# A change to a kernel

A Trainium2 kernel in Tile. Each change is traced through the code before it is run; then its result is given, and at the end why.

## The reference

~~~python
import numpy as np
def setup_inputs():
    m, k, n = 4096, 4096, 4096
    return {
        "a": np.random.randn(m, k).astype(np.float32),
        "b": np.random.randn(k, n).astype(np.float32),
        "bias": np.random.randn(n).astype(np.float32),
    }
def reference(a: np.ndarray, b: np.ndarray, bias: np.ndarray) -> np.ndarray:
    return np.tanh(np.matmul(a, b) + bias)
import numpy as _np_drawn
_drawn = setup_inputs
def setup_inputs():
    _np_drawn.random.seed(43460892)
    return _drawn()
~~~

## The kernel

This version passes the check below. Parts that the changes do not touch are left out, as marked.

~~~python
from contextlib import ExitStack
import concourse.bass as bass
import concourse.tile as tile
from concourse import mybir
from concourse._compat import with_exitstack
from concourse.bass import ds
P = 128
QP = 32
NB = 512
NCW = 2 * NB
T = 16
TB = 4
TP = T // 2
PLAIN = 3
WARM = 8
fp32 = mybir.dt.float32
fp16 = mybir.dt.float16
bf16 = mybir.dt.bfloat16
ADD = mybir.AluOpType.add
SUB = mybir.AluOpType.subtract
MUL = mybir.AluOpType.mult
TANH = mybir.ActivationFunctionType.Tanh
COPY = mybir.ActivationFunctionType.Copy
PRODUCTS = {
    0: ("m2", "s2", "b11"),
    2: ("m5", "s5", "b22"),
    4: ("m3", "a11", "d3"),
    5: ("m1", "s1", "d1"),
    6: ("m4", "a22", "d4"),
    8: ("m6", "s6", "e6"),
    10: ("m7", "s7", "e7"),
}
SLOTS = 7
LEAD = 3
BEHIND = {"m7": 9}, {"m4": 3}
ONE_BASE, ONES = 5, 3
ONE_AT = {"m3": 4, "m1": 6, "m4": 4}
ONE_FROM = SLOTS * ONE_BASE - 1
FIRST = {0: 6, 2: 0, 4: 4, 5: 5, 6: 2, 8: 8, 10: 10}
LAST = (ds(0, 384), ds(384, 128))
TWICE = (1, 2, 3)
TWO = {"m3": ("a11", "d3", "c", 0), "m4": ("a22", "d4", "d", 1), "m6": ("s6", "e6", "w", None),
       "m2": ("s2", "b11", "z", None), "m5": ("s5", "b22", "d", None), "m7": ("s7", "e7", "d", None)}
FOUR = ((0, 0), "t1", (1, 0), "t2", "t3", (1, 1), "t4")
ADDED = {c: {("m2", "t3"): (-12, -10), ("m6", "t3"): (2, 5)} for c in TWICE}
STAGED = {c: (-8, -6, -4, 1, 4, 7) for c in TWICE}
ASIDE = {1: (-13, -11, -9, 1, 3, 6), 2: (-13, -11, -9, 1, 3, 6), 3: (-12, -7, -10, -2, 6, 4)}
SAVED = {1: (-7, -5, 8, 10), 2: (-7, -5, 8, 10)}
LATER = (4, -3, 5, -1), (3, -3, 4, -1)
SPARED = (0, 1)
S6_AT = 2
AWAY = {"m5": -14, "m7": -3}
FORMED = (10, 11, 12, 13), (15, 16, 17, 18)
AHEAD = (), ("a21", "a11")
KEPT_AT = {
    ("m5", "t1"): -7, ("m5", "t3"): -6, ("m5", "t2"): -3, ("m5", "t4"): -2,
    ("m7", "t1"): -4, ("m7", "t2"): 0, ("m7", "t3"): 3, ("m7", "t4"): 1,
}
FOURS = {1: 2, 2: 2, 3: 2}
CAST = [(2, blk, i, i) for i in range(2) for blk in (2, 3)]
CAST += [(3, blk, *half) for half in ((0, 1), (1, 0), (0, 0), (1, 1)) for blk in range(2)]
AHEAD_OF = [SLOTS * 5 + 3 * i for i in range(16)]
CASTING = {1: (-12, -12, -11, -11, 12, 13, 15, 17), 2: (-12, -12, -11, -11, 12, 13, 15, 17)}
CASTING_AT = {"first": (0, 1, 2, 9), "middle": (2, 9)}
BACK = {
    1: {
        ("e6", 0): 6, ("e6", 1): 7, ("m7", "t3"): 7, ("guest", "a21"): 8, ("guest", "a12"): 10,
        ("b11", 0): 10, ("b11", 1): 10, ("b11", 2): 10, ("b11", 3): 10,
        ("m5", "t3"): 10, ("nat", 0): 11, ("nat", 1): 11, ("m3", "t3"): 11, ("m4", "t3"): 14,
    },
    2: {
        ("e6", 0): 6, ("e6", 1): 7, ("m7", "t3"): 7, ("b11", 0): 10, ("b11", 1): 10, ("b11", 2): 10, ("b11", 3): 10,
        ("m5", "t3"): 10, ("m3", "t3"): 16, ("m4", "t3"): 17,
        ("b12", 0): 18, ("b12", 1): 18, ("b21", 0): 19, ("b21", 1): 19,
    },
}
OVER_FOUR = {"t3": (0, 1)}
HALF = (ds(0, NB // 2), ds(NB // 2, NB // 2))
QUADS = ("a11", "a12", "a21", "a22")
SUMS = {
    "s2": ("a21", "a22", SUB), "s5": ("a12", "a11", SUB), "s1": ("a22", "a11", SUB),
    "s6": ("s2", "s1", ADD), "s7": ("s1", "s5", SUB),
}
ORDER = "ABCCBAABCCBAABCCBAABCCBA"
ROWS = {"A": (0, 1), "B": (2, 3), "C": (4, 5)}
CTILES = (("e7_2", "e6_2"), ("e7_3", "e6_3"))
# ... lines 87 to 94 left out
):
    nc = tc.nc
    M, K = a.shape
    K2, N = b.shape
    assert (M, K, K2, N) == (4096, 4096, 4096, 4096)
    NC = N // NCW
    NP = M // (2 * P)
    KQ = K // 4
    singles = ctx.enter_context(tc.tile_pool(name="singles", bufs=1))
    bops = ctx.enter_context(tc.tile_pool(name="bops", bufs=1))
    quads = ctx.enter_context(tc.tile_pool(name="quads", bufs=2))
    sums = ctx.enter_context(tc.tile_pool(name="sums", bufs=2))
    spare = ctx.enter_context(tc.tile_pool(name="spare", bufs=1))
    wide = ctx.enter_context(tc.tile_pool(name="wide", bufs=8))
    temps = ctx.enter_context(tc.tile_pool(name="temps", bufs=2))
    outs = ctx.enter_context(tc.tile_pool(name="outs", bufs=3))
    halves = ctx.enter_context(tc.tile_pool(name="halves", bufs=1))
    psum = ctx.enter_context(tc.tile_pool(name="psum", bufs=1, space=bass.MemoryType.PSUM))
    dram = ctx.enter_context(tc.tile_pool(name="dram", bufs=1, space=bass.MemoryType.DRAM))
    ctx.enter_context(tc.manual_schedule())
    def tt(out_, in0, in1, op):
        nc.vector.tensor_tensor(out=out_, in0=in0, in1=in1, op=op)
    zeros = singles.tile([P, NB // 2], fp16, name="zeros")
    idle = bops.tile([P, NB], fp16, name="idle", tag="d4_3")
    ident = singles.tile([P, P], fp16, name="ident")
    scratch = [dram.tile([P, 4, T, P], fp16, name=f"scratch_{i}") for i in range(NP)]
    def bank(n, s, what):
        two = items[n][2] is not None
        if what == "w":
            return banks[5 + 2 * (n % 2)]
        if what == "z":
            return banks[4 + 2 * (n % 2) + (s if two else 0)]
        return banks[(0 if what == "d" else 2) + (s if two else n % 2)]
# ... lines 128 to 141 left out
    for c in TWICE:
        alone = [
            n for n, item in enumerate(items)
            if item[0] == c and item[2] is None and (c > 1 or item[1][0] in early)
        ]
        alone = alone[: len(alone) // 2 * 2]
        firsts[alone[0]] = c
        begins[c], ends_with[c] = alone[FOURS[c]], alone[-1] + 1
        partner.update(zip(alone[: FOURS[c] : 2], alone[1 : FOURS[c] : 2]))
    second = {v: k for k, v in partner.items()}
    ones = {n: n + 1 for n in range(ONE_BASE, ONE_BASE + 2 * ONES, 2)}
    behind_one = {v: k for k, v in ones.items()}
    twos = {*partner, *second}
    fours = {n for c in FOURS for n in range(begins[c], ends_with[c])}
    guests = {(ends_with[1], "a12"), (ends_with[1], "a21")}
    def beginning(n):
        return begins.get(items[n][0], len(items))
    def order_of(n):
        if n < LEAD:
            return [(pos, PRODUCTS[FIRST[pos]]) for pos in PRODUCTS]
        if n in ones:
            return sorted((ONE_AT.get(p[0], pos), p) for pos, p in PRODUCTS.items() if p[0] != "m3")
        if n in behind_one:
            return [(pos, p) for pos, p in PRODUCTS.items() if p[0] != "m3"]
        moved = {ends_with[1]: BEHIND[0], ends_with[1] + 1: BEHIND[1]}.get(n, {})
        return sorted((moved.get(p[0], pos), p) for pos, p in PRODUCTS.items())
    def again(n):
        return items[n][3]
    def stays(n):
        return n + 2 < len(items) and items[n + 2][3]
    def natural(n):
        c, pairs, part, _ = items[n]
        return not again(n) and (c == 0 or (c == 1 and pairs[0] not in early))
    def kept(n):
        c, pairs, part, _ = items[n]
        return natural(n) and (c == 1 or pairs[0] in early)
    nat, aset = {}, {}
    def load_nat(n, r, parts=(0, 1)):
        c, pairs, part, _ = items[n]
        for u in parts:
            if n < LEAD:
                tl = wide.tile([P, 4, KQ // 2], fp16, name="nat", tag="wide")
# ... lines 184 to 189 left out
            elif part is None:
                pool, tag = (quads, ("a21", "a12")[u]) if n - 2 in fours and not r else (wide, "wide")
                tl = pool.tile([P, 2, KQ], fp16, name="nat", tag=tag)
                for q in (0, 2, 1, 3):
# ... lines 194 to 198 left out
            else:
                tl = wide.tile([P, 4, KQ // 2], fp16, name="nat", tag="wide")
                for q in (0, 2, 1, 3):
# ... lines 202 to 205 left out
                    )
            nat[n, r, u] = tl
    def quad(n, name):
        if name not in aset[n]:
            pool, tag = (wide, "wide") if (n, name) in guests else (quads, name)
            aset[n][name] = pool.tile([P, T, P], fp16, name=name, tag=tag)
        return aset[n][name]
# ... lines 213 to 225 left out
    def turn(n, name, u):
        c, pairs, part, _ = items[n]
        r, h = int(name[1]) - 1, int(name[2]) - 1
        src = nat[n, r, u].rearrange("P mb (b h k) -> P mb b h k", h=2, k=TB * QP)[:, :, :, h, :]
        if part is None and n >= LEAD:
            dst = quad(n, name)[:, :, ds(u * 2 * QP, 2 * QP)]
        else:
            dst = quad(n, name)[:, ds(u * TP, TP), :]
        transpose(dst, src, h == 0 and not part and not (u and n < LEAD))
    def stored(n, name):
        c, pairs, part, _ = items[n]
        i = QUADS.index(name)
        if part is None:
            return [(quad(n, name), scratch[pairs[0]][:, i, :, :])]
        return [
            (quad(n, name)[:, ds(s * TP, TP), :], scratch[p][:, i, ds(part * TP, TP), :])
            for s, p in enumerate(pairs)
        ]
    def keep(n, name):
        if kept(n):
            for here, there in stored(n, name):
                nc.sync.dma_start(out=there, in_=here)
    def fetch(n, name, queue=nc.sync):
        for here, there in stored(n, name):
            queue.dma_start(out=here, in_=there)
    def get(n, name):
        if not natural(n):
            fetch(n, name)
    turns = [0]
    early_fetch = set()
    def new_sum(shape, dt, name, n=None):
        pool = sums
        if n is None or not (n in fours or items[n][0] in FOURS and (not again(n) or items[n][2] in SPARED) and n < beginning(n)):
            turns[0] += 1
            pool = spare if turns[0] % 3 == 0 or n in range(2, ONE_BASE + 2 * ONES) else sums
        return pool.tile(shape, dt, name=name, tag="sum")
    def by_four(x):
        return x if len(x.shape) == 4 else x.rearrange("p (a b) m -> p a b m", b=TB)
    def asum(n, name, half=None):
        s = aset[n]
        over = {"s2": "a21", "s5": "a12", "s6": "a21", "s7": "a12"}.get(name)
        if name == "s1" and n in fours:
            over = "a11"
        if name in ("s2", "s5"):
            s[name] = s[over]
            if not natural(n):
                return
        elif over is None or stays(n):
            s[name] = new_sum([P, T, P], fp16, name, n)
        else:
            s[name] = s[over]
        x, y, op = SUMS[name]
        if len(s[name].shape) == 4:
            tt(s[name], by_four(s[x]), by_four(s[y]), op)
            return
        ts_ = ds(0, T) if half is None else ds(half * TP, TP)
        tt(s[name][:, ts_], s[x][:, ts_], s[y][:, ts_], op)
    bop, raw = {}, {}
    side = bops.tile([P, TB, NCW], fp16, name="side", tag="side")
    def new_bop(name, blk):
        if blk == 0 and name in ("b11", "e6"):
            bop[name, blk] = side[:, :, ds(0 if name == "b11" else NB, NB)]
        else:
            bop[name, blk] = bops.tile([P, TB, NB], fp16, name=f"{name}_{blk}", tag=f"{name}_{blk}")
        return bop[name, blk]
    cast = {}
    def cast_b(c, blk, h, j):
        to = dram.tile([P, TB, NB], fp16, name=f"cast_{c}_{blk}_{h}_{j}")
        for i in range(4):
            load_b(to, c, blk, h, j, quarters=(i,))
            if i == 3:
                cast[c, blk, h, j] = to
            yield
    def load_b(dst, c, blk, h, j, nt=TB, queue=nc.gpsimd, quarters=(0, 2, 1, 3)):
# ... lines 300 to 303 left out
        off = b.offset + (2 * blk + h) * TB * QP * N + c * NCW + j * NB
        dx, dt = (1, QP) if h or blk else (TB, 1)
        for t in range(0, TB, nt):
            for q in quarters:
# ... lines 308 to 312 left out
    def load_raw(name, c, blk, queue=nc.gpsimd):
        raw[name, blk] = wide.tile([P, TB, NB], fp16, name=name, tag="wide")
        nt = TB // 2 if c == 2 and name == "b21" else TB
        load_b(raw[name, blk], c, blk, *((0, 1) if name == "b12" else (1, 0)), nt, queue)
    def load_op(name, c, blk):
        queue = nc.sync if c == 2 else nc.gpsimd
        load_b(new_bop(name, blk), c, blk, *((0, 0) if name == "b11" else (1, 1)), queue=queue)
    def bsum(name, blk):
        x, y, op = {
            "d3": ("b12", "b22", ADD), "d1": ("b11", "b22", SUB), "d4": ("b11", "b21", ADD),
            "e6": ("b11", "b12", ADD), "e7": ("b21", "b22", ADD),
        }[name]
        x, y = (bop[i, blk] if (i, blk) in bop else raw[i, blk] for i in (x, y))
        tt(new_bop(name, blk), x, y, op)
    bias_bc = singles.tile([P, NCW], fp32, name="bias_bc")
    def load_bias(c):
        nb = NB if c == NC - 1 else NCW
        for n0 in range(0, NCW, nb):
            src = bias[ds(c * NCW + n0, nb)]
            nc.sync.dma_start(
                out=bias_bc[:, ds(n0, nb)],
                in_=bass.AP(tensor=src.tensor, offset=src.offset, ap=[[0, P], *src.ap]),
            )
    def bias_parts():
        x = bops.tile([2 * QP, 2, NB], fp32, name="x", tag="d1_1")
        parts = bops.tile([2 * QP, 3, NB], bf16, name="parts", tag="d4_1")
        pick = bops.tile([2 * QP, 2, P], bf16, name="pick", tag="e6_1")
        nc.vector.memset(idle, 0.0)
        nc.vector.memset(ident, 1.0)
        nc.vector.memset(x[:, 0], 0.0)
        nc.sync.dma_start(out=x[::QP, 0], in_=bias[:NCW].rearrange("(j n) -> j n", n=NB))
        nc.vector.memset(pick, 0.0)
        for j in range(2):
            nc.vector.memset(pick[ds(j * QP, 1), j], 1.0)
        return x, parts, pick
    def split_bias(i, x, parts, pick):
        if i == 0:
            nc.vector.tensor_scalar(
                out=parts[:, 0], in0=x[:, 0], scalar1=3e38, scalar2=-3e38,
                op0=mybir.AluOpType.min, op1=mybir.AluOpType.max,
            )
            tt(x[:, 1], x[:, 0], parts[:, 0], SUB)
        else:
            nc.vector.tensor_copy(parts[:, 1], x[:, 1])
            tt(parts[:, 2], x[:, 1], parts[:, 1], SUB)
    def spread_bias(x, parts, pick):
        ps = [psum.tile([P, NB], fp32, name="spread", tag=f"ps_{4 + j}") for j in range(2)]
        for i in range(3):
            for j in range(2):
                nc.tensor.matmul(ps[j], pick[:, j], parts[:, i], start=i == 0, stop=i == 2)
        for j in range(2):
            nc.scalar.copy(bias_bc[:, ds(j * NB, NB)], ps[j])
# ... lines 365 to 367 left out
        st = state[n, 0]
# ... lines 369 to 406 left out
    def store(o, pair, r, c, j):
        nc.sync.dma_start(
            out=out[ds((2 * pair + r) * P, P), ds(c * NCW + j * NB, NB)], in_=o
        )
    def new_out():
        return outs.tile([P, NB], fp32, name="o", tag="o")
    def result(src, *where, o=None):
        if o is None:
            o = new_out()
        nc.scalar.activation(o, src, TANH)
        store(o, *where)
    def after(n, s, what, st):
# ... lines 419 to 421 left out
        if what == "m2":
# ... lines 423 to 425 left out
            if n in second:
                st["ds"] = temps.tile([P, NB], fp32, name="ds", tag="ds")
# ... lines 428 to 430 left out
            st["s"] = temps.tile([P, NB], fp32, name="s", tag="sc")
            tt(st["s"], st["z"], add12, SUB)
        elif what == "m5":
            st["c"] = bank(n, s, "c")
            if n in twos or n in ones or n in behind_one:
                tt(st["s"], st["z"], st["s"], SUB)
                if n in second or n in behind_one:
                    twice_after(n, "m3")
            else:
                tt(st["c"], st["z"], st["s"], SUB)
        elif what == "m3":
            if last:
                st["cs"] = temps.tile([P, NB], fp32, name="cs", tag="sc")
                nc.scalar.copy(st["cs"], st["c"])
                if not first:
                    tt(st["cs"], st["cs"], asides[pair][2], ADD)
                result(st["c"], pair, 0, c, 1)
            else:
                asides[pair] = [
                    tl[:, i]
                    for tl in (wide.tile([P, 2, NB], fp32, name="aside", tag="wide") for _ in range(2))
                    for i in range(2)
                ]
                nc.scalar.copy(asides[pair][1], st["c"])
        elif what == "m1":
            if last:
                st["v"] = bank(n, s, "v")
                if n in partner or n in ones:
                    twice_four(n, "m3", 2)
                if n < len(items) - 1:
                    tt(st["v"], st["cs"], st["z"], SUB)
                else:
                    st["w"] = bank(n - 1, s, "z")
                    for to, half in ((st["v"], LAST[0]), (st["w"], LAST[1])):
                        tt(to[:, half], st["cs"][:, half], st["z"][:, half], SUB)
            else:
                st["v"] = bank(n, s, "v")
                nc.scalar.activation(st["v"], st["z"], COPY, scale=-1.0)
        elif what == "m4":
            if last:
                st["ds"] = temps.tile([P, NB], fp32, name="ds", tag="ds")
# ... lines 472 to 475 left out
            else:
                nc.scalar.copy(asides[pair][0], st["d"])
        elif what == "m6":
            if last:
                result(st["v"], pair, 1, c, 1)
            else:
                nc.scalar.copy(asides[pair][2], st["v"])
        else:
# ... lines 484 to 490 left out
            else:
                nc.scalar.activation(asides[pair][3], st["z"], COPY, scale=-1.0)
    lefts, rights, away = [], {}, {}
    def new_right(what, *names):
        for name in names:
            rights[what, name] = wide.tile([P, TP, NB // 2], fp16, name="g", tag="wide")
    def new_lefts():
        lefts[:] = [
            tl[:, ds(i * TP, TP)]
            for tl in (wide.tile([P, T, P], fp16, name="h", tag="wide") for _ in range(2))
            for i in range(2)
        ]
    def quarter(what, r, j, i):
        return bop[TWO[what][1], 2 * r + i][:, :, HALF[j]]
    def part_of(form, i):
        return form[i] if isinstance(form, list) else form[:, ds(i * TB, TB)]
    def four_right(what, name, to, made=None):
        for i in range(2):
            here = part_of(to, i)
            of = part_of(made, i) if made is not None else None
            if name == "t1":
                tt(here, quarter(what, 0, 1, i), quarter(what, 0, 0, i), SUB)
            elif name == "t2":
                tt(here, of, quarter(what, 1, 1, i), ADD)
            elif name == "t3":
                tt(here, quarter(what, 0, 1, i), quarter(what, 1, 1, i), ADD)
            else:
                tt(here, quarter(what, 1, 0, i), of, SUB)
    def kept_form(what, name):
        if name == "t3":
            four_right(what, name, [quarter(what, 0, 1, i) for i in range(2)])
        else:
            four_right(what, name, rights[what, name], rights.get((what, {"t2": "t1", "t4": "t2"}.get(name))))
    def move(what, c, out_, *names, queue=nc.gpsimd):
        for name, (r, j) in OVER_FOUR.items():
            if names and name not in names:
                continue
            if out_:
                away[what, c, name] = dram.tile([P, TP, NB // 2], fp16, name=f"away_{what}_{c}_{name}")
            for i in range(2):
                there = away[what, c, name][:, ds(i * TB, TB)]
                here = quarter(what, r, j, i)
                (nc.sync if out_ else queue).dma_start(*(there, here) if out_ else (here, there))
    def new_one(name):
        pool, tag = (wide, "wide") if name == "t4" else (sums, "sum")
        rights["m3", name] = pool.tile([P, TP, NB // 2], fp16, name="one", tag=tag)
    def end_ones():
        rights.clear()
        del lefts[:]
        owner.clear()
        placed.clear()
        move("m3", 0, False)
    def twice_after(n, what):
        c, (pair,), part, _ = items[n]
        st = state[n, 0]
        if what == "m3":
            st["cs"] = temps.tile([P, NB], fp32, name="cs", tag="sc")
            tt(st["cs"], st["c"], st["s"], ADD)
            result(st["cs"], pair, 0, c, 1)
        else:
            tt(st["ds"], st["ds"], st["d"], ADD)
            result(st["ds"], pair, 1, c, 0)
    forms, queue = {}, []
    staged = {}
    def new_form(what, name):
        forms[what, name] = dram.tile(
            [P, TP, NB // 2], fp16, name=f"form_{what}_{(*FOUR, (0, 1)).index(name)}"
        )
    def put_four(what, name):
# ... lines 560 to 566 left out
        if name in ("t1", "t3"):
            staged.clear()
            staged[what, name] = spare.tile([P, TP, NB // 2], fp16, name="stage", tag="sum")
            four_right(what, name, staged[what, name])
        else:
            made = staged.pop((what, {"t2": "t1", "t4": "t2"}[name]))
            pool = sums if name == "t2" else spare
            staged[what, name] = pool.tile([P, TP, NB // 2], fp16, name="stage", tag="sum")
            four_right(what, name, staged[what, name], made)
        nc.gpsimd.dma_start(out=forms[what, name], in_=staged[what, name])
    def put_sum(what, name, add):
        if not add:
            new_form(what, name)
        x, y = (0, 1), (1, 1)
        for i in range(2):
            nc.gpsimd.dma_start(
                out=forms[what, name][:, ds(i * TB, TB)], in_=quarter(what, *(y if add else x), i),
                accum_op=ADD if add else mybir.AluOpType.bypass,
            )
    corners = {}
    def put_corner(name, blk):
        corners[name, blk] = dram.tile([P, TB, NB // 2], fp16, name=f"corner_{name}_{blk}")
        nc.gpsimd.dma_start(out=corners[name, blk], in_=bop[name, blk][:, :, HALF[1]])
    def bring_block(name, blk, queue=nc.gpsimd):
        what = {"b11": "m2", "e6": "m6"}[name]
        r, i = divmod(blk, 2)
        to = new_bop(name, blk)
        for j in range(2):
            there = corners[name, blk] if (r, j) == (0, 1) else forms[what, (r, j)][:, ds(i * TB, TB)]
            queue.dma_start(out=to[:, :, HALF[j]], in_=there)
    owner = {}
    free, held, placed, left_count, homes, returned = [], {}, {}, [0], {}, []
    def pull_four():
        if queue and free:
            what, name = queue.pop(0)
            tag = held[what, name] = free.pop(0)
            pool = spare if tag == "sum" else bops
            rights[what, name] = pool.tile([P, TP, NB // 2], fp16, name="form", tag=tag)
            nc.gpsimd.dma_start(out=rights[what, name], in_=forms[what, name])
    def let_go(what, name):
        tag = held.pop((what, name))
        if returned and not queue and tag != "sum":
            name, blk = tag[:-2], int(tag[-1])
            if (name, blk) not in BACK[returned[0]]:
                bring_block(name, blk)
        else:
            free.append(tag)
        pull_four()
    def half_of(n, what, h):
        return by_four(aset[n][TWO[what][0]])[:, ds(h * TP // TB, TP // TB)]
    def place_for(n, what, name):
        first = {"v3": "v1", "v4": "v2"}.get(name)
        if first and n in fours:
            k = next(i for i in range(4) if owner.get(i) == (what, first))
        else:
            k = left_count[0] % 4
            left_count[0] += 1
        owner[k] = what, name
        placed[what, name] = lefts[k]
        return lefts[k]
    def left(n, what, name):
        of = {"v2": "v1", "v4": "v2"}.get(name)
        if of:
            assert (what, of) in owner.values()
            of = by_four(placed[what, of])
        place = by_four(place_for(n, what, name))
        if name == "v1":
            tt(place, half_of(n + 1, what, 0), half_of(n + 1, what, 1), SUB)
        elif name == "v2":
            tt(place, half_of(n, what, 0), of, SUB)
        elif name == "v3":
            tt(place, half_of(n + 1, what, 0), half_of(n, what, 0), SUB)
        else:
            tt(place, half_of(n, what, 1), of, SUB)
    def pair_of(n, what):
        return [bank(i, 0, homes.get(what, TWO[what][2])) for i in (n, n + 1)]
    def between(n, what):
        if n not in fours:
            return bank(n, 0, "w")[:, HALF[TWO[what][3]]]
        i, where, half = {
            "m4": (n, "w", 0), "m3": (n + 1, "w", 0), "m2": (n, "w", 1), "m5": (n + 1, "w", 1),
            "m6": (n, "c", 0), "m7": (n + 1, "c", 0),
        }[what]
        return bank(i, 0, where)[:, HALF[half]]
# ... lines 651 to 664 left out
    def third(src, spread=False):
        if spread:
            x = new_out()[:, ds(0, NB // 2)]
        else:
            x = halves.tile([P, NB // 2], fp32, name="x", tag="x")
        nc.scalar.copy(x, src)
        return x
    thirds = {}
    def group0(n, what):
        p, q = pair_of(n, what)
        multiply(n, what, p[:, HALF[0]], (0, 0), (0, 0))
        nc.scalar.copy(p[:, HALF[1]], p[:, HALF[0]])
        multiply(n, what, between(n, what), "v1", "t1")
    def group1(n, what, spread=False):
        p, q = pair_of(n, what)
        multiply(n, what, p[:, HALF[0]], (0, 1), (1, 0))
        multiply(n, what, p[:, HALF[1]], "v2", "t2")
        nc.scalar.copy(q[:, HALF[0]], p[:, HALF[1]])
        x = thirds[what] = third(between(n, what), spread)
        return (
            lambda: tt(p[:, HALF[1]], p[:, HALF[1]], x, ADD),
            lambda: tt(q[:, HALF[1]], q[:, HALF[0]], x, ADD),
        )
    def single(n, what, *numbers):
        p, q = pair_of(n, what)
        for i in numbers:
            if i == 3:
                multiply(n, what, p[:, HALF[1]], "v4", (1, 1))
            else:
                multiply(n, what, q[:, HALF[0]], *(("v3", "t3") if i == 7 else ((1, 1), "t4")))
    adds = {}
    def twice_four(n, what, group):
        if group == 0:
            group0(n, what)
# ... lines 699 to 709 left out
    def four_clear(n, what):
        seed(n, TWO[what][2], 0)
        seed(n, "w", TWO[what][3])
    def whole(n, left_, right, parts=None, anew=False, steps=range(T)):
        at = by_four(aset[n][left_])
        for to, half in parts or ((bank(n, 0, "z"), ds(0, NB)),):
            for t in steps:
                nc.tensor.matmul(
                    to[:, half], at[:, t // TB, t % TB], bop[right, t // TB][:, t % TB, half],
                    start=anew and t == 0, stop=t == T - 1, skip_group_check=True,
                )
    def resident(what, name):
        if what == "m7" and name in ("t1", "t2"):
            j = ("t1", "t2").index(name)
            rights[what, name] = [side[:, :, ds(j * NB + i * NB // 2, NB // 2)] for i in range(2)]
        elif name != "t3":
            pool, tag = {
                ("m7", "t4"): (bops, "e6_1"), ("m5", "t4"): (spare, "sum"),
            }.get((what, name), (sums, "sum"))
            rights[what, name] = pool.tile([P, TP, NB // 2], fp16, name="form", tag=tag)
        kept_form(what, name)
    def resident_at(k):
        for form, at in KEPT_AT.items():
            if at == k:
                resident(*form)
    def seed(n, where, half):
        nc.scalar.copy(bank(n, 0, where)[:, HALF[half]], zeros)
    def give_back(c, step):
        for (name, part), at in BACK[c].items():
# ... lines 739 to 750 left out
    def four(n):
# ... lines 752 to 757 left out
        st = {i: state.setdefault((i, 0), {}) for i in (p, q)}
        def forms_at(k):
            if first:
                resident_at(k)
        def step(k):
            if leave:
                give_back(c, k)
            elif not last and k in CASTING_AT["first" if first else "middle"]:
                cast_on()
        def one_whole(what, i, steps=range(T)):
            _, left_, right = next(v for v in PRODUCTS.values() if v[0] == what)
            at = "w" if what == "m6" else "z"
            whole(i, left_, right, ((bank(i, 0, at), ds(0, NB)),), what == "m6", steps)
        def store_half(o, i, r, j, queue):
            queue.dma_start(
                out=out[ds((2 * pair[i] + r) * P, P), ds(c * NCW + r * NB + HALF[j].start, HALF[j].size)],
                in_=o[:, HALF[j]],
            )
        def end(name, i, r, j):
            nc.scalar.activation(st[i][name], st[i][name], TANH)
            store(st[i][name], pair[i], r, c, j)
        def take_d(i):
            st[i]["ds"] = temps.tile([P, NB], fp32, name="ds", tag="ds")
            tt(st[i]["ds"], bank(i, 0, "d"), bias_bc[:, :NB], ADD)
        def take_c(i):
            st[i]["s"] = temps.tile([P, NB], fp32, name="s", tag="sc")
            tt(st[i]["s"], bank(i, 0, "c"), bias_bc[:, NB:], ADD)
        def take_m2(i):
            tt(st[i]["ds"], st[i]["ds"], bank(i, 0, "z"), ADD)
            result(st[i]["ds"], pair[i], 1, c, 0, o=place("m2", i))
        def place(what, i):
            if not leave:
                return new_out()
            if i == p:
                st[p][what] = wide.tile([P, 2, NB], fp32, name="o", tag="wide")
            return st[p][what][:, i - p]
        def take_m5(i):
            st[i]["o"] = place("m5", i)
            tt(st[i]["o"], st[i]["s"], bank(i, 0, "d"), ADD)
            end("o", i, 0, 1)
        def less_m5(i):
            tt(st[i]["ds"], st[i]["ds"], bank(i, 0, "d"), SUB)
        def take_m1(i):
            tt(st[i]["s"], st[i]["s"], bank(i, 0, "z"), SUB)
        def take_m6(i, anew=False, later=False):
            tt(st[i]["s"], st[i]["s"], bank(i, 0, "w"), ADD)
            if anew:
                seed(i, "w", 0)
            if leave and natural(m + 1):
                result(st[i]["s"], pair[i], 1, c, 1)
            elif later:
                left_over.append(lambda: end("s", i, 1, 1))
            else:
                end("s", i, 1, 1)
        def take_m7(i, anew=False, later=False):
            tt(st[i]["ds"], st[i]["ds"], bank(i, 0, "z" if leave else "d"), SUB)
            if anew:
                seed(i, "d", 0)
            if later:
                left_over.append(lambda: end("ds", i, 0, 0))
            else:
                end("ds", i, 0, 0)
        def less_m1(i):
            tt(st[i]["ds"], st[i]["ds"], bank(i, 0, "z"), SUB)
# ... lines 822 to 983 left out
            def take(what, i, half, src):
                name, at, op, scale, r = ends[what]
                tt(st[i][name][:, half], st[i][name][:, half], src, op)
# ... lines 987 to 1028 left out
    def take_d(n):
        st = state[n, 0]
        st["ds"] = temps.tile([P, NB], fp32, name="ds", tag="ds")
        nc.scalar.copy(st["ds"], st["d"])
    STAGES = [(w, f) for w in ("m2", "m6") for f in ("t1", "t2", "t4", "t3")]
# ... lines 1034 to 1038 left out
        for stage, slots in added.items():
            for add, at in enumerate(slots):
                at_slot(s0 + at, put_sum, *stage, add)
        for at, stage in zip(
            STAGED[c] + ASIDE[c],
            [i for i in STAGES if i not in added] + [(w, f) for w in ("m2", "m6") for f in ((0, 0), (1, 0), (1, 1))],
        ):
            at_slot(s0 + at, put_four, *stage)
        for at, (name, blk) in zip(SAVED.get(c, ()), (("b11", 0), ("b11", 1), ("e6", 0), ("e6", 1))):
# ... lines 1048 to 1053 left out
        def slot(at):
            for f, args in work.pop(SLOTS * p + at, ()):
                if f in (put_four, put_sum, put_corner, cast_on):
                    f(*args)
# ... lines 1058 to 1111 left out
    def lead_bias(n):
        nc.scalar.copy(bank(n, 0, "d"), bias_bc[:, :NB])
    def set_aside(st):
        st["zs"] = temps.tile([P, NB], fp32, name="zs", tag="sc")
        nc.scalar.copy(st["zs"], st["z"])
    def lead_add(n):
        c, (pair,), part, _ = items[n]
        st = state[n, 0]
        if n == 0:
            set_aside(st)
        tt(st["d"], st["d"], st["zs"], ADD)
        st["ds"] = temps.tile([P, NB], fp32, name="ds", tag="ds")
        nc.scalar.copy(st["ds"], st["d"])
    def lead_after(n, what, st):
# ... lines 1126 to 1131 left out
        elif what == "m3":
            st["cs"] = temps.tile([P, NB], fp32, name="cs", tag="sc")
            nc.scalar.copy(st["cs"], st["c"])
            result(st["d"], pair, 1, c, 0)
        elif what == "m1":
            st["v"] = st["c"]
            tt(st["v"], st["cs"], st["w"], SUB)
        elif what == "m5":
            o = new_out()
            tt(o, st["cs"], st["z"], ADD)
            nc.scalar.activation(o, o, TANH)
            store(o, pair, 0, c, 1)
            tt(st["ds"], st["ds"], st["z"], SUB)
        elif what == "m6":
            result(st["v"], pair, 1, c, 1)
        elif what == "m7":
# ... lines 1148 to 1152 left out
    def at_slot(slot, f, *args):
        work.setdefault(slot, []).append((f, args))
    def prepare(n):
        s0 = SLOTS * (n - 1)
        part = items[n][2]
        if again(n):
            at_slot(s0, lambda: aset[n].update((i, aset[n - 2][i]) for i in QUADS))
        elif natural(n):
            loads = {0: (-5, -4), 1: (4, 5), 2: (6, 7)}.get(n, (s0 - 7, s0 - 4))
            for r in (1, 0):
                at_slot(loads[r if n in behind_one else 1 - r], load_nat, n, r)
                if n == 1 and r:
                    at_slot(loads[0], store_ends, "A")
            turns = {
                0: (("a22", (-2, -1)), ("a21", (-2, -1)), ("a11", (3, 3)), ("a12", (3, 4))),
                1: (("a22", (5, 6)), ("a21", (5, 6)), ("a11", (8, 9)), ("a12", (8, 9))),
# ... lines 1169 to 1172 left out
            }.items()])
            if n in behind_one:
                turns = [(i, (s0 + x, s0 + y)) for i, (x, y) in (
                    ("a11", (0, 1)), ("a22", (2, 2)), ("a21", (3, 3)), ("a12", (4, 5)),
                )]
            if n == 4 and n not in behind_one:
                turns[0] = "a22", (s0 + 1, s0 + 1)
            if n - 3 in fours and part is not None:
                turns[0] = "a22", (s0 + 1, s0 + 2)
            if n - 2 in fours:
                turns = [("a22", (3, 3)), ("a21", (4, 4)), ("a11", (5, 8)), ("a12", (6, 8))]
                turns = [(i, (s0 + x, s0 + y)) for i, (x, y) in turns]
            for name, at in turns:
                at_slot(at[0], turn, n, name, 0)
            for name, at in turns:
                at_slot(at[1], turn, n, name, 1)
                if n == 0 and name == "a22":
# ... lines 1190 to 1192 left out
        else:
# ... lines 1194 to 1197 left out
            ):
                if part == 1 and n - 2 in fours and name != "a12":
                    continue
                if name == "a12" and n - 2 not in twos and n > LEAD + 1 and n - 2 not in fours:
                    early_fetch.add(n)
                elif name != "a12" or n - 2 not in twos:
                    at_slot(s0 + at, fetch, n, name)
        late = stays(n)
        end_ = n == len(items) - 1
        sums_at = {"s2": 4, "s5": 6, "s1": 9}
        sums_at["s6"] = 12 if late else 13 if end_ else 10
        sums_at["s7"] = 15 if late else 12 if end_ else 13
        if n == 0:
            at_slot(-1, asum, n, "s2", 1)
            at_slot(-1, keep, n, "a21")
            sums_at = {"s1": 10, "s5": 11, "s6": 12, "s7": 14}
        elif n == 1:
            sums_at = {"s2": 6, "s1": 10, "s5": 10, "s6": 13, "s7": 15}
        elif n == 2:
            sums_at = {"s2": 6, "s1": 8, "s5": 10, "s6": 12, "s7": 14}
        elif n == 3:
            sums_at["s2"] = 3
        elif n - 2 in partner:
            sums_at["s2"] = 3
        if natural(n) and n - 2 in fours:
            sums_at["s2"], sums_at["s5"] = 5, 8
        if n - 2 in twos and n not in twos and part is None:
            sums_at["s5"] = 8
        for name, at in sums_at.items():
            at_slot(s0 + at, asum, n, name)
            if natural(n) and name in ("s2", "s5") and not stays(n):
                at_slot(s0 + at, keep, n, "a21" if name == "s2" else "a12")
        if natural(n) and stays(n):
            for at, name in zip(LATER[part], ("a22", "a21", "a11", "a12")):
                at_slot(SLOTS * (n + 2) + at, keep, n, name)
        if n < LEAD:
            at_slot(s0 + 11, lead_add, n)
            if n:
                at_slot(s0 + 4, lead_bias, n)
    def change(c, part, n):
        s0 = SLOTS * n
        blks = (2 * part, 2 * part + 1)
        for i, blk in enumerate(blks):
# ... lines 1241 to 1243 left out
            at_slot(s0 + (8 if part else -2), load_raw, "b21", c, blk)
            s1 = s0 + 2 * part + i
            at_slot(s1 + 8, bsum, "d3", blk)
            at_slot(s1 + 9, bsum, "e6", blk)
            at_slot(s1 + 11, bsum, "d1", blk)
            at_slot(s1 + 12, bsum, "d4", blk)
            at_slot(s1 + 13, bsum, "e7", blk)
    mb = {}
    def opening_b(i, *js):
        for j in js or (0, 1):
            name = f"b{i % 2 + 1}{j + 1}"
            if i % 2 == j:
                load_op(name, 0, i // 2)
            else:
                load_raw(name, 0, i // 2)
    def right(kt, j):
        i, t = divmod(kt, TB)
        name = f"b{i % 2 + 1}{j + 1}"
        return (bop if i % 2 == j else raw)[name, i // 2][:, t, :]
    def down(m, j, k0, k1, fresh=False, stop=False):
        for kt in range(k0, k1):
            nc.tensor.matmul(
                mb[m % 4, j], aq[m, kt // T][:, kt % T, :], right(kt, j),
                start=fresh and kt == k0, stop=stop and kt == k1 - 1, skip_group_check=True,
            )
    aq = {}
    for h in range(2):
        for m in range(4):
            aq[m, h] = quads.tile([P, T, P], fp16, name=f"o{QUADS[m]}", tag=QUADS[m])
        for m in ROWS["C"]:
            aq[m, h] = bops.tile([P, T, P], fp16, name="ao", tag=CTILES[h][m - 4])
    rest = [(temps, "sc"), (temps, "ds"), (outs, "o"), (temps, "sc"), (temps, "ds"), (outs, "o"), (outs, "o")]
    taken = [0]
    def narrow(name):
        pool, tag = rest[taken[0] % len(rest)]
        taken[0] += 1
        return pool.tile([P, NB], fp32, name=name, tag=tag)
    spill = {}
    def put_aside(m, j):
        spill[m, j] = narrow("spill")
        nc.scalar.copy(spill[m, j], mb[m % 4, j])
    def bring_back(m, j):
        nc.scalar.copy(mb[m % 4, j], spill.pop((m, j)))
    def add_bias(m, aside):
        for j in range(2):
            to = spill[m, j] if aside else mb[m, j]
            tt(to, to, bias_bc[:, ds(j * NB, NB)], ADD)
    landed = {}
    def land(key, m, k0, nk, nrow=2):
        tl = new_sum([P, 4 * nrow, nk * QP], fp16, "land")
        for q in (0, 2, 1, 3):
            src = a[ds(m * P, nrow * P), ds(q * KQ + k0 * QP, nk * QP)]
            nc.gpsimd.dma_start(
                out=tl[ds(q * QP, QP)], in_=src.rearrange("(mb p) k -> p mb k", p=QP)
            )
        landed[key] = (tl, m, k0, nk)
    def turn_in(key, rows, k0=None, nk=None):
        tl, m0, l0, ln = landed[key]
        k0, nk = (l0, ln) if k0 is None else (k0, nk)
        for m in rows:
            src = tl[:, ds(4 * (m - m0), 4), ds((k0 - l0) * QP, nk * QP)]
            transpose(
                aq[m, k0 // T][:, ds(k0 % T, nk), :],
                src.rearrange("P mb (b k) -> P mb b k", k=min(nk, TB) * QP), k0 == 0,
            )
    def fill(n, w):
        ps = psum.tile([P, NB], fp32, name="warm", tag="ps_3")
        for i in range(n):
            nc.tensor.matmul(
                ps[:, ds(0, w)], idle[:, :P], idle[:, :w], start=i == 0, stop=i == n - 1
            )
    first = new_sum([P, 4, 4, TB * QP], fp16, "first")
    coarse = [bops.tile([P, 4, TB * QP], fp32, name="coarse", tag=t) for t in ("d3_1", "d3_2")]
    def load_first(m, queue, out_):
        src = a[ds(m * P, P), :].rearrange("p (q k) -> p q k", q=4)[:, :, ds(0, TB * QP)]
        queue.dma_start(out=out_, in_=src)
# ... lines 1320 to 1341 left out
    def turn_first(m, copy):
        if m < 2:
            copy(first[:, m], coarse[m])
        if m == 0:
            split_bias(0, *bias_tiles)
        tp = psum.tile([P, TB, P], fp16, name="tp", tag=f"ps_{4 + m}")
        for t in range(TB):
            nc.tensor.transpose(tp[:, t, :], first[:, m, :].rearrange("P q (x t) -> P t (q x)", t=TB)[:, t], ident)
        for t in range(0, TB, 2):
            copy(aq[m, 0][:, ds(t, 2), :], tp[:, ds(t, 2), :])
# ... lines 1352 to 1363 left out
    for m in range(4):
        for j in range(2):
            mb[m, j] = psum.tile([P, NB], fp32, name=f"ps_{2 * m + j}", tag=f"ps_{2 * m + j}")
    banks = [mb[i] for i in ((3, 0), (0, 0), (2, 1), (1, 0), (2, 0), (0, 1), (3, 1), (1, 1))]
    ends = {}
    def end(m, j):
        if m in ROWS["C"]:
            if m not in ends:
                ends[m] = wide.tile([P, 2, NB], fp32, name="ends", tag="wide")
            o = ends[m][:, j]
        else:
            ends[m, j] = o = narrow("o") if m in ROWS["B"] or (m, j) == (0, 1) else new_out()
        nc.scalar.activation(o, mb[m % 4, j], TANH)
    def store_ends(g):
        for j in range(2):
            for m in reversed(ROWS[g]):
                nc.gpsimd.dma_start(
                    out=out[ds(m * P, P), ds(j * NB, NB)],
                    in_=ends[m][:, j] if g == "C" else ends[m, j],
                )
# ... lines 1384 to 1414 left out
    def last_visit(j):
        for m in ROWS["A"]:
            down(m, j, 7 * TB, 8 * TB, stop=True)
            end(m, j)
# ... lines 1419 to 1451 left out
    for n in range(len(items)):
        aset[n] = {}
        if n not in fours:
            prepare(n)
    for c in range(1, NC):
        n = next(n for n in range(len(items)) if items[n][0] == c)
        change(c, 0, n - 2)
        change(c, 1, n - 1)
        at_slot(SLOTS * (n - 1) + 3, load_bias, c)
    for c in TWICE:
        s0 = SLOTS * next(n for n in range(len(items)) if items[n][0] == c)
        at_slot(s0 + 10, rights.clear)
        at_slot(s0 + 10, new_right, "m4", "t1", "t2")
        if c == 2:
            at_slot(s0 + 10, new_right, "m4", "t4")
        at_slot(s0 + 10, new_right, "m3", "t1", "t2")
        at_slot(s0 + 12, new_right, "m3", "t4")
        if c != 2:
            at_slot(s0 + 14, new_right, "m4", "t4")
        for name, m3_at, m4_at in zip(("t1", "t2", "t4", "t3"), *FORMED):
            at_slot(s0 + m3_at, kept_form, "m3", name)
            at_slot(s0 + m4_at, kept_form, "m4", name)
# ... lines 1474 to 1478 left out
    def cast_on():
        next(casts, None)
    for at in AHEAD_OF:
        at_slot(at, cast_on)
    for c in FOURS:
        begin_four(c)
        for at in CASTING.get(c, ()):
            at_slot(SLOTS * (begins[c] - 2) + at, cast_on)
    groups = {}
    for n in partner:
        s0 = SLOTS * n
        for what, at, slots in (("m3", 2, (1, 2, 3, 4)), ("m4", 5, (4, 5, 6, 7))):
            for name, where in zip(("v1", "v2", "v3", "v4"), slots):
                at_slot(s0 + where, left, n, what, name)
            at_slot(s0 + at, four_clear, n, what)
        for at, what, group in (
            (2, "m3", 0), (4, "m3", 1), (6, "m4", 0), (6, "m3", 3), (7, "m4", 1), (8, "m4", 2), (9, "m4", 3),
        ):
            groups.setdefault(s0 + at, []).append((n, what, group))
    at_slot(ONE_FROM - 1, move, "m3", 0, True)
    for i, name in enumerate(("t1", "t2", "t4", "t3")):
        if name != "t3":
            at_slot(ONE_FROM + i, new_one, name)
        at_slot(ONE_FROM + i, kept_form, "m3", name)
    at_slot(ONE_FROM + 1, new_lefts)
    for n in ones:
        s0 = SLOTS * n
        for name, at in zip(("v1", "v2", "v3", "v4"), (3, 4, 5, 5)):
            at_slot(s0 + at, left, n, "m3", name)
        at_slot(s0 + 3, four_clear, n, "m3")
        for at, group in ((4, 0), (5, 1), (7, 3)):
            groups.setdefault(s0 + at, []).append((n, "m3", group))
    at_slot(SLOTS * (ONE_BASE + 2 * ONES) - 6, end_ones)
    for c in FOURS:
        if c < NC - 1:
            for what, at in AWAY.items():
                at_slot(SLOTS * (begins[c] - 2) + at, move, what, c, True)
    handed = {s for c in FOURS for s in range(SLOTS * (begins[c] - 2) + 8, SLOTS * ends_with[c])}
    for slot in range(1 - len(ORDER), SLOTS * len(items)):
        if slot in handed:
            if slot - 1 not in handed:
                c = max(c for c in FOURS if SLOTS * (begins[c] - 2) < slot)
                turn_over(c)
                for n in range(begins[c], ends_with[c], 2):
                    four(n)
# ... lines 1524 to 1528 left out
        elif slot == 3:
            last_visit(0)
            last_visit(1)
        for n in (slot // SLOTS - 1, slot // SLOTS):
            if n < 0 or n in fours:
                continue
            for pos, p in order_of(n):
                if SLOTS * n + pos == slot and (p[0] not in ("m3", "m4") or n not in twos):
                    product(n, *p)
        for group in groups.get(slot, ()):
            twice_four(*group)
_INS = ['a', 'b', 'bias']
_OUTS = [((4096, 4096), 'float32')]
def kernel(**inputs):
# ... lines 1543 to 1549 left out
    for name in _INS:
# ... lines 1551 to 1554 left out
        args.append(nc.dram_tensor(f"in_{name}_dram", a.shape, _mybir.dt.from_np(a.dtype), kind="ExternalInput").ap())
    for i, (shape, dtype) in enumerate(_OUTS):
        dt = _mybir.dt.from_np(_np.dtype(dtype))
        args.append(nc.dram_tensor(f"out_{i}_dram", shape, dt, kind="ExternalOutput").ap())
# ... lines 1559 to 1564 left out
~~~

## The check

Each version is built for the chip and then run in the instruction-level simulator with its race detector on. The run must end, and the outputs must be finite and agree with the reference within bounds. A version can fail by a data race, a semaphore race, a deadlock, NaN or inf, wrong values, a read of memory that it has not written, or a refusal by the build. The simulator fills memory that was never written with NaN and refuses most reads of bytes that still belong to an earlier tile. Tile gives a tile its slot at its first write; tiles of one tag take their slots in the order in which the code first writes them, while other ready work may be reordered; a deadlock over slots is found when the kernel is built.

## Change 1, to the kernel above

~~~diff
--- before.py
+++ after.py
@@ -34,7 +34,7 @@
 LEAD = 3
 BEHIND = {"m7": 9}, {"m4": 3}
 ONE_BASE, ONES = 5, 3
-ONE_AT = {"m3": 4, "m1": 6, "m4": 4}
+ONE_AT = {"m1": 8, "m4": 5, "m6": 10}
 ONE_FROM = SLOTS * ONE_BASE - 1
 FIRST = {0: 6, 2: 0, 4: 4, 5: 5, 6: 2, 8: 8, 10: 10}
 LAST = (ds(0, 384), ds(384, 128))
@@ -66,7 +66,7 @@
     1: {
         ("e6", 0): 6, ("e6", 1): 7, ("m7", "t3"): 7, ("guest", "a21"): 8, ("guest", "a12"): 10,
         ("b11", 0): 10, ("b11", 1): 10, ("b11", 2): 10, ("b11", 3): 10,
-        ("m5", "t3"): 10, ("nat", 0): 11, ("nat", 1): 11, ("m3", "t3"): 11, ("m4", "t3"): 14,
+        ("m5", "t3"): 10, ("nat", 0): 11, ("m3", "t3"): 11, ("nat", 1): 11, ("m4", "t3"): 14,
     },
     2: {
         ("e6", 0): 6, ("e6", 1): 7, ("m7", "t3"): 7, ("b11", 0): 10, ("b11", 1): 10, ("b11", 2): 10, ("b11", 3): 10,
@@ -257,14 +257,14 @@
         pool = sums
         if n is None or not (n in fours or items[n][0] in FOURS and (not again(n) or items[n][2] in SPARED) and n < beginning(n)):
             turns[0] += 1
-            pool = spare if turns[0] % 3 == 0 or n in range(2, ONE_BASE + 2 * ONES) else sums
+            pool = spare if turns[0] % 3 == 0 or n in range(2, ONE_BASE) else sums
         return pool.tile(shape, dt, name=name, tag="sum")
     def by_four(x):
         return x if len(x.shape) == 4 else x.rearrange("p (a b) m -> p a b m", b=TB)
     def asum(n, name, half=None):
         s = aset[n]
         over = {"s2": "a21", "s5": "a12", "s6": "a21", "s7": "a12"}.get(name)
-        if name == "s1" and n in fours:
+        if name == "s1" and (n in fours or n in ones or n in behind_one):
             over = "a11"
         if name in ("s2", "s5"):
             s[name] = s[over]
@@ -532,8 +532,8 @@
                 here = quarter(what, r, j, i)
                 (nc.sync if out_ else queue).dma_start(*(there, here) if out_ else (here, there))
     def new_one(name):
-        pool, tag = (wide, "wide") if name == "t4" else (sums, "sum")
-        rights["m3", name] = pool.tile([P, TP, NB // 2], fp16, name="one", tag=tag)
+        pool = spare if name == "t4" else sums
+        rights["m3", name] = pool.tile([P, TP, NB // 2], fp16, name="one", tag="sum")
     def end_ones():
         rights.clear()
         del lefts[:]
@@ -544,7 +544,9 @@
         c, (pair,), part, _ = items[n]
         st = state[n, 0]
         if what == "m3":
-            st["cs"] = temps.tile([P, NB], fp32, name="cs", tag="sc")
+            st["cs"] = st["s"]
+            if n not in ones and n not in behind_one:
+                st["cs"] = temps.tile([P, NB], fp32, name="cs", tag="sc")
             tt(st["cs"], st["c"], st["s"], ADD)
             result(st["cs"], pair, 0, c, 1)
         else:
@@ -1221,6 +1223,8 @@
             sums_at["s2"] = 3
         if natural(n) and n - 2 in fours:
             sums_at["s2"], sums_at["s5"] = 5, 8
+        if n in ones:
+            sums_at.update(s1=14, s6=15, s7=15)
         if n - 2 in twos and n not in twos and part is None:
             sums_at["s5"] = 8
         for name, at in sums_at.items():
@@ -1503,12 +1507,12 @@
     at_slot(ONE_FROM + 1, new_lefts)
     for n in ones:
         s0 = SLOTS * n
-        for name, at in zip(("v1", "v2", "v3", "v4"), (3, 4, 5, 5)):
+        for name, at in zip(("v1", "v2", "v3", "v4"), (3, 4, 5, 6)):
             at_slot(s0 + at, left, n, "m3", name)
         at_slot(s0 + 3, four_clear, n, "m3")
-        for at, group in ((4, 0), (5, 1), (7, 3)):
+        for at, group in ((4, 0), (6, 1), (8, 3)):
             groups.setdefault(s0 + at, []).append((n, "m3", group))
-    at_slot(SLOTS * (ONE_BASE + 2 * ONES) - 6, end_ones)
+    at_slot(SLOTS * (ONE_BASE + 2 * ONES) - 5, end_ones)
     for c in FOURS:
         if c < NC - 1:
             for what, at in AWAY.items():
~~~

### Trace

1. Hunks in order.
- `ONE_AT`: for n in `ones`, m1 moves 6→8, m4 4→5, m6 8→10. Touches PSUM banks z, d, v.
- `BACK[1]`: ("m3","t3") now precedes ("nat",1), both at step 11.
- `new_sum`: the forced `spare` range shrinks to 2..4.
- `asum`: s1 overwrites a11 for `ones` and `behind_one`.
- `new_one`: t4 moves from tag "wide" to `spare`/"sum".
- `twice_after`: "cs" aliases "s" for ones and behind_one (tag "sc", 2 slots).
- `prepare`: for ones, s1=14, s6=15, s7=15.
- Schedule: v4 5→6, group 1 5→6, group 3 7→8, `end_ones` one slot later.

2. Numbers. `ones` = {5:6, 7:8, 9:10}, and `ONE_FROM` = 34. With S = 7n, `prepare` uses s0 = S−7. In each slot, products of `slot // SLOTS - 1` come first, then those of `slot // SLOTS`, then groups. The line that runs `work` is left out (1524–1528) but stands above the products.

For a ones item p, with q = p+1:
- p products: m2 S, m5 S+2, m4 S+5, m1 S+8, m6 S+10, m7 S+10.
- p sums: s2 S−3, s5 S−1, s1 S+7, s6 and s7 S+8.
- q products: m2 S+7, m5 S+9, m1 S+12, m4 S+13, m6 S+15, m7 S+17.
- q sums: s1 S+9, s6 S+10, s7 S+13 (the not-late values).
- m3: lefts S+3..S+6, group 0 S+4, group 1 S+6, group 3 S+8, group 2 inside `after` of m1(p) at S+8.

3. Is a11 read after s1 overwrites it? `TWO["m3"]` reads a11 of p and q through `half_of`. For p, s1 is written in the work of S+7.
- `left` reads a11(p) at S+4 (v2), S+5 (v3) and S+6 (v4), all earlier.
- The direct operands (0,0) and (0,1) of groups 0 and 1 go at S+4 and S+6, also earlier.
- `single` number 4 uses left operand (1,1), which follows the pattern of v1's `half_of(n + 1, …)`, so a11(q). It is issued at S+8 in group 2 or 3, before s1(q) at S+9.
- s5(p) reads a11 at S−1, and s5(q) at S+6.

`multiply` and most of `twice_four` are left out. By the printed slots, every a11 reader precedes the overwrite.

4. Does `keep` of a11 see the overwritten tile? For natural, non-staying items its slot is in left-out lines of `prepare`. The printed late keep needs `stays(n)`, and `items` is left out. Neither can be settled from the printed lines.

5. Do the sums precede their products? s1 at S+7 precedes m1 at S+8. `SUMS["s6"]` = s2 + s1 is written over a21, whose last product reader is m2 at S. s7 = s1 − s5 is written over a12, whose last reader is m5 at S+2. Both are written at S+8 and read at S+10. For q, s1 S+9 precedes m1 S+12, s6 S+10 precedes m6 S+15, and s7 S+13 precedes m7 S+17. All hold.

6. Slots of "sum". t1 and t2 take both `sums` slots and t4 takes the single `spare` slot. t4 is first written at slot 36 and held until group 2 or 3 of n=9 at slot 71.
- Does items 5..10 ask `new_sum` for a tile meanwhile? With `over = "a11"`, s1 no longer does. s6 and s7 do so only under `stays(n)`, from left-out `items`. The non-staying path takes `s[name] = s[over]`.
- Item 4's s1 is in `spare`, written at 21+9 = 30. It is read by m1 at 33, by s6 at 31 and by s7 at 34. Slot 36 therefore finds it released.
- Item 11's s1 is at 70+9 = 79, after slot 71.

No wait cycle forms on the printed path.

7. Does the a11 tile now live too long for `quads` (2 slots)? a11(p) is last read by m1 and s6/s7 at S+8. a11(q) is last read by s7 at S+13. The next a11 writers are the turns of p+2 (s0 = S+7, offsets left out) and of q+2 at the earliest at its s0+0 = S+14. The second comes after S+13. The first is needed by `left` v2 at S+18, and its offset is not printed. A write at S+7 would wait on later vector work, so this remains an open build-deadlock risk.

8. Tag "sc", 2 slots. s(p) is allocated at S and s(q) at S+7. Group 3 at S+8 comes after m1(p).

The m1 `after` runs `twice_four(n, "m3", 2)` and then `tt(st["v"], st["cs"], st["z"], SUB)`. cs(p) must exist there. In the base code, m1(p) ran at S+6, before group 3 at S+7 and before m5(q) at S+9. So cs(p) comes from group 2 in the left-out part of `twice_four`, and that order is kept.

Without the alias, cs(p) would be a third live "sc" tile beside s(p) and s(q). With `st["cs"] = st["s"]` only two are live. s(p) is released at S+8, and s(q) after m1(q) at S+12. s(p+2) arrives at S+14. The previous q's tile ends at S−2, before s(p) at S.

The in-place `tt(st["cs"], st["c"], st["s"], ADD)` has one PSUM input and an identical SBUF input and output, which is legal. `result` writes a separate `o`, so cs survives for m1. "s" has no later reader after that.

9. PSUM banks. For `part is None`, z = banks[4+2(n%2)], w = banks[5+2(n%2)], d = banks[n%2], and c and v = banks[2+n%2].
- m3 owns c(p), c(q) and half of w(p) from S+3 to S+8.
- v(p) shares the bank of c(p). It is written after cs(p) is taken in the same `after`, then accumulated by m6 at S+10 and read out.
- The previous q has the parity of q. Its m6 ends at S+1, before group 1 writes c(q) at S+6.
- z(p): m2 S, m5 S+2, m1 S+8, m7 S+10, and next use at S+14.
- d(p): m4 at S+5.
- `st["c"]` for q is set at m5(q), S+9, after group 3 at S+8 in issue order, and `twice_after(q)` reads it then.

The p and q parities differ, so m2(q) at S+7 and m1(p) at S+8 use different z banks. Tile orders cross-engine pairs on one bank. `product` is left out, so its bank choice per product is not verified.

10. `end_ones` moves to 77−5 = 72. The last group 3 is at 63+8 = 71, so `rights.clear()` and `move("m3", 0, False)` follow the last reader of t3. m3 of item 11 is at 81, after the restore. `place_for` rotates over four lefts. v1 of the next pair, at S+17, comes after all readers at S+8.

11. `BACK[1]`: only the issue order within step 11 changes, between a DMA into d3 quarters and `load_nat`. `give_back` is partly left out, and the printed lines show distinct destinations. Space does not grow, since t4 is 8×256×2 = 4096 B, the size of a [T, P] fp16 sum.

12. Weighing. No printed line yields a certain fault. The riskiest new access is s1 written over a11(p) at S+7. It is closed by `sums_at.update(s1=14, …)` lying after v4 and group 1 at S+6, and for q by S+9 following group 3 at S+8. Possible faults remain in unprinted lines:
- a slot deadlock on a11 or "sum" (steps 6 and 7), which the build would find first;
- wrong values from a late `keep` (step 4).

The version is expected to pass.

Verdict before the run: it passes the check (chance of passing: 70 in 100).

### Result

The version passed the check. It also gave the right result on a Trainium2 chip.

## Why change 1 passed

A near version deadlocked:

~~~text
DeadlockException: Deadlock detected!
Tile cs_2132 (needed by I-2133, InstTensorTensor from kernel.py::116) is waiting for a slot of tag 'sc' of pool 'temps' (bufs=2); all of that tag's slots are held by s_1905, s_2095.
Tile nat_2179 (needed by I-2180, InstDMACopy from kernel.py::195) is waiting for a slot of tag 'wide' of pool 'wide' (bufs=8); all of that tag's slots are held by h_1886, h_1887, nat_1871, nat_1876, nat_1960, nat_1965, nat_2068, nat_2073.
If the tiles on a line above must be live at the same time, raise bufs= for their tag or give some of them another tag.
  line 1561, in kernel: with _tile.TileContext(nc) as tc:
~~~

From that version to this one:

~~~diff
--- before.py
+++ after.py
@@ -545,5 +545,7 @@
         st = state[n, 0]
         if what == "m3":
-            st["cs"] = temps.tile([P, NB], fp32, name="cs", tag="sc")
+            st["cs"] = st["s"]
+            if n not in ones and n not in behind_one:
+                st["cs"] = temps.tile([P, NB], fp32, name="cs", tag="sc")
             tt(st["cs"], st["c"], st["s"], ADD)
             result(st["cs"], pair, 0, c, 1)
~~~

The tightest place is tag "sc" of `temps` (bufs=2). Take p in `ones`, q = p+1 and S = 7p. `st["s"]` of p is allocated by `after` at m2 (S), and that of q at S+7.

The change moves m1(p) from S+6 to S+8. cs(p), which `tt(st["v"], st["cs"], st["z"], SUB)` needs there, is therefore now formed after s(q) exists. It likely comes from group 2 in the left-out part of `twice_four`.

The near version asked for a fresh "sc" tile for cs. Its first write, `tt(st["cs"], st["c"], st["s"], ADD)`, is also the last reader of s(p), so that slot cannot be freed first. s(q) is freed only by the same line for q, which needs a slot too.

The message names this: cs_2132 waits while s_1905 and s_2095 hold both slots, likely s(p) and s(q). The rule comes from the message: a tile waits until a slot of its tag is released. The "wide" line is likely a consequence, since the diff does not touch that tag. The build gave no program.

`st["cs"] = st["s"]` makes the add in place, so at most two "sc" tiles are live. The original kernel allocated cs the same way. It was protected by m1(p) at S+6, before s(q) at S+7.

The trace in hindsight. The forecast was right. Step 8 decided it: without the alias, cs(p) is "a third live" tile beside s(p) and s(q), as the near run shows. Step 12 ranked s1 over a11 as riskiest instead.

Step 7 names a true reader but not the first one in "needed by `left` v2 at S+18": s5 of p+2 already reads that a11 at S+14−1 = S+13.

Steps 3, 4, 6, 7, 8, 9 and 11 rested on left-out lines (`multiply`, `twice_four`, `items`, `prepare`, `product`, `give_back`), and step 3 guessed which a11 the (1,1) operand reads. The build settles the slot doubts of steps 6 and 7. The correct values, on the chip as well, settle the `keep` doubt of step 4.

To carry over. When a schedule change moves one item's step past the next item's allocation in the same tag, recount the live tiles of that tag against bufs at the new slot. An instruction that reads an old tile and first writes a new one of that tag needs both slots at once.
